# A change to a kernel

A Trainium2 kernel in raw Bass. Each change is traced through the code before it is run; then its result is given, and at the end why.

## The inputs

From the reference program:

~~~python
D_MODEL = 2048
BATCH = 1
SEQ = 256
DEPTH = 1
HEAD_DIM = 64
N_HEADS_SWA = 16
N_KV_SWA = 2
N_HEADS_FOX = 16
WINDOW = 128
BLOCK = 128
D_FF = 5632
CONV_WIDTH = 3
EPS = 1e-6
D_SWA = N_HEADS_SWA * HEAD_DIM
D_KV_SWA = N_KV_SWA * HEAD_DIM
D_FOX = N_HEADS_FOX * HEAD_DIM
D_MIX = D_SWA + D_FOX
D_IN = D_SWA + 2 * D_KV_SWA + 3 * D_FOX + N_HEADS_FOX
CTX_LEN = 256
GRID_W = 64
N_Q_HEADS = D_MODEL // (2 * HEAD_DIM)
N_KV_HEADS = N_Q_HEADS // 4
ATTN_WIDTH = N_Q_HEADS * HEAD_DIM
KV_WIDTH = N_KV_HEADS * HEAD_DIM
POOL_WINDOWS = (2, 4, 8, 16)
POOL_GROUPS = len(POOL_WINDOWS)
POOL_WIDTH = D_MODEL - ATTN_WIDTH
POOL_GROUP_DIM = POOL_WIDTH // POOL_GROUPS
MIX_WIDTH = ATTN_WIDTH + POOL_WIDTH
IN_WIDTH = ATTN_WIDTH + 2 * KV_WIDTH + POOL_WIDTH
D_FF_2 = 4 * D_MODEL
ROPE_BASE = 10000.0
N_MOD = 6
NEG_INF = -1e30
_drawn_inputs = setup_inputs
def setup_inputs(seed=0):
    out = dict(first_inputs(seed))
    for name, value in second_inputs(seed + 1).items():
        if name != "x":
            out[name + "_2"] = value
    return out
def setup_inputs(seed=0):
    import zlib
    import numpy as np
    out = dict(_drawn_inputs(seed))
    spreads = {}
    factors = {'conv_b': 3.515,
     'ctx_2': 6.005,
     'norm_attn_w_2': 8.0,
     'norm_mlp_w_2': 8.0,
     'b_ada_2': 2.928,
     'attn_sink_2': 8.0,
     'pool_scale_2': 4.858,
     'final_norm_w_2': 2.91}
    for name, (base, spread) in spreads.items():
        noise = np.random.default_rng([zlib.crc32(name.encode()), seed]).standard_normal(out[name].shape)
        drawn = base * np.exp(spread * noise) if base else spread * noise
        out[name] = __import__('jax').numpy.asarray(drawn.astype(out[name].dtype))
    for name, factor in factors.items():
        out[name] = (out[name] * factor).astype(out[name].dtype)
    return out
~~~

## The kernel

This version passes the check below. Parts that the changes do not touch are left out, as marked.

~~~python
from contextlib import ExitStack
import numpy as np
import concourse.bass as bass
from concourse import mybir
F32 = mybir.dt.float32
F32R = mybir.dt.float32r
ALU = mybir.AluOpType
ACT = mybir.ActivationFunctionType
AX_X = mybir.AxisListType.X
P = 128
TOK = 256
NB = TOK // P
D = 2048
# ... lines 14 to 16 left out
EPS = 1e-6
N = 512
CK = N // P
LOADK = 4
STEPK = 2
# ... lines 22 to 29 left out
W_IN2 = 2560
# ... lines 31 to 33 left out
GROUPS2 = 4
# ... lines 35 to 45 left out
PV = DH + 1
# ... lines 47 to 49 left out
FIRST_LOAD, FIRST_EVAC = {}, {}
_l = _e = 0
for _name, _n, _per in PHASES:
    FIRST_LOAD[_name], FIRST_EVAC[_name] = _l, _e
    _l += _n * _per
# ... lines 55 to 60 stand in the diff
    p = np.arange(P)[:, None]
    c = np.arange(TOK)[None, :]
# ... lines 63 to 84 left out
        lo, hi = np.clip(q - w // 2, 0, TOK), np.clip(q - w // 2 + w, 0, TOK)
        pool[:, g, :] = ((s >= lo) & (s < hi)) / (hi - lo).astype(np.float32) - (s == q)
    return t, np.ascontiguousarray(pool.reshape(NB, P, len(WINDOWS) * TOK).transpose(1, 0, 2))
def build(nc, a):
    ctx = ExitStack()
    base = (nc.sbuf_base + 63) // 64 * 64
    top = [base]
    at = {}
    def region(name, size):
        at[name] = top[0]
        top[0] += size
    KB_ = 1024
# ... lines 97 to 107 left out
    def place(name, shape, where, off=0, dt=F32):
        return nc.alloc_sbuf_tensor_at(name, shape, dt, offset=at[where] + off)
# ... lines 110 to 117 left out
    raw = place("raw", [P, 8, STEPK, N], "raw")
    w_hi = place("w_hi", [P, 4, STEPK, N], "whi", dt=F32R)
    w_lo = place("w_lo", [P, 4, STEPK, N], "wlo", dt=F32R)
    h_hi = place("h_hi", [P, KT, TOK], "h", dt=F32R)
    h_lo = place("h_lo", [P, KT, TOK], "h", 16 * KB_, F32R)
# ... lines 123 to 132 left out
    u_buf = place("u_buf", [P, NB, N], "tmp")
    conv = place("conv", [P, CK, TOK], "tmp", 4 * KB_)
# ... lines 135 to 157 left out
    pt2 = place("pt2", [P, 4, N], "tmp")
    tab2 = place("tab2", [P, C_END - C_MASK], "tmp", 8 * KB_)
# ... lines 160 to 165 stand in the diff
    junk = place("junk", [P, N], "tmp", 8 * KB_)
    stage = place("stage", [P, 7, P], "y", 4 * KB_)
    consts = small("consts", [P, P + 8])
    ident, qscale = consts[:, 0:P], consts[:, P:P + 8]
# ... lines 170 to 175 left out
    adac = small("adac", [P, 8, KT])
    silu = small("silu", [P, 2, KT])
    comb = small("comb", [P, KT])
# ... lines 179 to 181 left out
    ssq = small("ssq", [P, 8])
    xx = small("xx", [P, NB])
    dots = small("dots", [P, 2, NB, 4])
    sums = small("sums", [P, 4])
    unused = small("unused", [P, 1])
    rstd = small("rstd", [P, 4])
    rstdx = small("rstdx", [P, NB])
    rstdc = small("rstdc", [P, NB])
    sq = small("sq", [P, NB, 4])
# ... lines 191 to 203 left out
    G = ctx.enter_context(nc.psum_tensor("G", [P, 4, N], F32))
# ... lines 205 to 211 left out
    hi_ready, lo_ready, step_done = sem("hi_ready"), sem("lo_ready"), sem("step_done")
    bank_evac = sem("bank_evac")
    turned, up_read = sem("turned"), sem("up_read")
# ... lines 215 to 221 left out
    squared, mean_ready, root_ready, rstd_ready = sem("squared"), sem("mean_ready"), sem("root_ready"), sem("rstd_ready")
    xn_act, xn_dve, prep_turned, tmp_act, tmp_dve, prep_hi, h_ready = (
        sem("xn_act"), sem("xn_dve"), sem("prep_turned"), sem("tmp_act"), sem("tmp_dve"), sem("prep_hi"), sem("h_ready"))
    x_new, crossed, block_done = sem("x_new"), sem("crossed"), sem("block_done")
    vchain = sem("vchain")
    row_full, x_again, ctx_in, tab1_in, tab2_in, pool_in, final_in = (
        sem("row_full"), sem("x_again"), sem("ctx_in"), sem("tab1_in"), sem("tab2_in"), sem("pool_in"), sem("final_in"))
# ... lines 229 to 238 left out
    g_turned, g_copied, g_stored = sem("g_turned"), sem("g_copied"), sem("g_stored")
# ... lines 240 to 248 left out
    w_ada = tiles(a["w_ada_2"][0])
    def tokens(t):
# ... lines 251 to 267 stand in the diff
        return src.rearrange("p (g d) -> p g d", d=DH).unsqueeze(2).broadcast_to([P, n, 2, DH])
# ... lines 269 to 275 left out
    NARROW = 7
# ... lines 277 to 436 left out
    def _(act):
# ... lines 438 to 440 left out
        def square(src, total, out=junk):
            if taken[0]:
                act.wait_ge(squared, taken[0])
            act.activation(out[:], src, ACT.Square, accum_out=total).then_inc(squared, 1)
            taken[0] += 1
# ... lines 446 to 454 stand in the diff
            def scale(q):
                cols = slice(q * UCOLS, q * UCOLS + UCOLS)
                act.activation(dst[:, 0, cols], src[:, 0, cols], ACT.Copy, scale=r(q)).then_inc(xn_act, 1)
            return scale
        def high(name, q, gain, hi, k0=0):
# ... lines 460 to 468 left out
        def high_shifted(name, q, gain, shift, hi):
            act.wait_ge(prep_turned, PREP[name] + q + 1)
            if q >= 2:
                act.wait_ge(h_ready, PREP[name] + q - 1)
            for j in range(2):
                k = 2 * q + j
                ins = act.activation(split_tmp(q)[:, TOK * j:TOK * j + TOK], bank(q)[:, TOK * j:TOK * j + TOK], ACT.Identity,
                                     scale=gain[:, k:k + 1], bias=shift[:, k:k + 1])
# ... lines 477 to 487 stand in the diff
                if s + k < STEPS:
                    hi(s + k, d)
        def body(s, d=0, post=None, n=8):
            his(s + 3, 3, d)
            if post:
                post[0]()
            his(s + 6, 1, d)
            if post:
                post[1]()
            his(s + 7, n - 4, d)
        def evac(dst, parity, func=ACT.Copy, width=N, s=None, d=0, scaled=False):
# ... lines 499 to 505 left out
        s0 = 2 * FIRST_LOAD["in1"]
# ... lines 507 to 534 left out
        s0 = 2 * FIRST_LOAD["in1"]
# ... lines 536 to 608 left out
        s0 = 2 * FIRST_LOAD["out1"]
        scale = scale_rows(o1, o1, lambda q: rstd[:, q // 4 * NB:q // 4 * NB + 1])
# ... lines 611 to 647 left out
        def begin(s, high, scale=lambda q: None):
# ... lines 649 to 687 left out
        def y_squares(c):
            act.wait_ge(bank_evac, FIRST_EVAC["down1c"] + 2 * c + 2)
            squares(c, lambda b: y[:, b, c * N:c * N + N])
            act.wait_ge(crossed, c + 1)
            squares(c, lambda b: y[:, b, c * N:c * N + N], sums=dots[:, 0])
        def ctx_squares(g):
            squares(g, lambda b: cx[:, b, g * N:g * N + N], sums=sqc)
        ctx_scale = scale_rows(cx, cx, lambda q: rstdc[:, 0:1])
        def down_body(s, c):
# ... lines 697 to 729 stand in the diff
            if g == "a":
# ... lines 731 to 748 left out
            for c in range(1, 4):
                if n == 6:
# ... lines 751 to 772 stand in the diff
            dst = q2t[:, 4 * g:4 * g + 2, :] if g < 2 else k2t[:, 2 * (g - 2), :].rearrange("p (a n) -> p a n", a=2)
            act.activation(dst, tt((7 + g) % 2)[:, 0:2, :], ACT.Copy).then_inc(qk_act, 1)
# ... lines 775 to 825 left out
        s0 = 2 * FIRST_LOAD["out2"]
        for q in range(4):
            high("out2", q, None, h_hi)
        for q in range(4, UNITS):
            hi(s0 + q - 1)
            high("out2", q, gains[:, POOL_S:], h_hi, 8)
# ... lines 832 to 847 stand in the diff
                act.wait_ge(turned, u + 1 + du)
                act.wait_ge(a_ready, u + du)
                act.activation(conv[:], tt(0), ACT.Square).then_inc(up_read, 1)
            return square, lambda: None
        def group2(s, u, d, du, begun=False, last=False):
            for c in range(4):
                if c == 0 and begun:
                    his(s + 8, 3)
                else:
                    body(s + 8 * c, d, post2(u + c - 1, du) if c else None)
                up_evac(c, s + 8 * c + 8, d, ACT.Relu)
            for c in range(4):
                body(s + 32 + 8 * c, d, None if c else post2(u + 3, du))
                if last and c:
                    new_squares("final")(c - 1)
        group2(s0, u0, 0, 0, begun=True)
        with act.Fori(0, GROUPS2 - 2) as g:
# ... lines 865 to 875 stand in the diff
    @block.vector
    def _(dve):
        chain = [0]
        def link(ins):
            chain[0] += 1
            ins.then_inc(vchain, 1)
            dve.wait_ge(vchain, chain[0])
        def lo(s, d=0, width=N):
# ... lines 884 to 891 stand in the diff
        def ada_op(run, k, d=0, dt=0):
# ... lines 893 to 913 left out
        def ada_finish(q):
            dve.wait_ge(ada_summed, q + 2)
            part, bufs = ADA_ORDER[q]
            dve.tensor_tensor(adac[:, part, :], T[:, 3, 0:KT], bada[:, KT * part:KT * part + KT], ALU.add)
            if len(bufs) == 2:
# ... lines 919 to 934 stand in the diff
                cols = slice(q * UCOLS, q * UCOLS + UCOLS)
                for b in blocks:
                    ins = dve.tensor_scalar(dst[:, b, cols], src[:, b, cols], r(q, b), None, ALU.mult)
                ins.then_inc(xn_dve, 1)
            return scale
        def low(name, q, gain, hi, lo_out, k0=0):
            dve.wait_ge(prep_hi, PREP[name] + q + 1)
            if gain is None:
                ins = dve.tensor_tensor(pair_of(lo_out, q), bank(q), pair_of(hi, q).bitcast(F32), ALU.subtract)
            else:
                for j in range(2):
                    k = 2 * q + j
                    ins = dve.scalar_tensor_tensor(out=lo_out[:, k, :], in0=bank(q)[:, TOK * j:TOK * j + TOK],
# ... lines 948 to 953 stand in the diff
        dve.memset(ones_col[:], 1.0)
        dve.wait_ge(pre_turned, 1)
        dve.tensor_copy(premix[:], G[:, 3, 0:KT]).then_inc(pre_ready, 1)
        dve.wait_ge(pre_ready, 1)
        s0 = 2 * FIRST_LOAD["in1"]
# ... lines 959 to 1104 left out
        scale = scale_rows(o1, o1, lambda q, b: rstd[:, q // 4 * NB + b:q // 4 * NB + b + 1])
# ... lines 1106 to 1110 left out
        s0 = 2 * FIRST_LOAD["out1"]
# ... lines 1112 to 1124 left out
        def weighed(c, b):
            dve.tensor_tensor(y[:, b, c * N:c * N + N], G[:, 2 * (c % 2) + b, :], row[:, c * N:c * N + N],
                              ALU.mult).then_inc(bank_evac, 1)
# ... lines 1128 to 1145 left out
        def residual(q, z=None):
            cols = slice(q * UCOLS, q * UCOLS + UCOLS)
            for b in range(NB):
                src = y[:, b, cols] if z is None else z(b)
                ins = dve.scalar_tensor_tensor(out=x[:, b, cols], in0=src, scalar=rstd[:, b:b + 1], in1=x[:, b, cols],
                                               op0=ALU.mult, op1=ALU.add)
            ins.then_inc(x_new, 1)
# ... lines 1153 to 1176 left out
        def body(s, d=0, post=None, n=8, adas=(), k0=0):
            adas = list(adas)
            for k in range(k0, n):
                lo(s + 3 + k, d)
                if post and k == 2:
                    post[0]()
                elif post and k == 3:
                    post[1]()
                elif not post or k >= 4:
                    left = n - k if not post else n - max(k, 4)
                    for _ in range(-(-len(adas) // left)):
                        ada_op(*adas.pop(0))
# ... lines 1189 to 1211 left out
        def down_evac(c, e, d=0):
            dve.wait_ge(step_done, e + d)
            for b in range(NB):
                dve.tensor_tensor(y[:, b, c * N:c * N + N], y[:, b, c * N:c * N + N], G[:, 2 * (c % 2) + b, :],
                                  ALU.add).then_inc(bank_evac, 1)
# ... lines 1217 to 1231 stand in the diff
            if c == 1:
                los(s + 3, 3)
# ... lines 1234 to 1238 left out
            elif c == 2:
                los(s + 3, 3)
# ... lines 1241 to 1256 stand in the diff
            link(dve.tensor_tensor(dst[:], dst[:], gains[:, norm:norm + KT], ALU.mult))
        tile = 0
        for g, n, run_up, run_down, fin_up, fin_down in (("a", 8, 4, 5, None, 1), ("b", 8, 7, 8, 2, 3),
# ... lines 1260 to 1280 left out
            for c in range(4):
# ... lines 1282 to 1286 left out
                if n == 8 or c < 3:
# ... lines 1288 to 1322 stand in the diff
            cols = slice(DH * first, DH * (first + heads))
# ... lines 1324 to 1326 left out
            for s in range(2):
                ins = dve.tensor_tensor(rot5[:, :, :, s, :], qk5[:, :, :, 1 - s, :],
# ... lines 1329 to 1337 left out
        s0 = 2 * FIRST_LOAD["in2"]
# ... lines 1339 to 1381 left out
        s0 = 2 * FIRST_LOAD["out2"]
# ... lines 1383 to 1387 left out
        for c in range(4):
            if c == 0:
# ... lines 1390 to 1396 stand in the diff
                for b in range(NB):
# ... lines 1398 to 1416 stand in the diff
                dve.tensor_copy(a_hi[:, 4 * c:4 * c + 4, :], conv[:]).then_inc(a_first, 1)
                dve.wait_ge(a_first, u + 1 + du)
                dve.tensor_tensor(a_lo[:, 4 * c:4 * c + 4, :], conv[:], a_hi[:, 4 * c:4 * c + 4, :].bitcast(F32),
                                  ALU.subtract).then_inc(a_ready, 1)
            return lambda: None, split
        def group2(s, u, d, du, first=0, dk=0, dt=0, begun=False, last=False):
# ... lines 1423 to 1427 left out
            for c in range(4):
# ... lines 1429 to 1434 left out
                elif c < 3:
                    down_evac(c, s + 32 + 8 * c + 8, d)
                    dve.wait_ge(bank_evac, FIRST_EVAC["mlp2"] + 16 * GROUPS2 - 8 + 2 * c + 2)
                    gated(c)
# ... lines 1439 to 1454 stand in the diff
            ins = dve.tensor_tensor(x[:, :, cols], x[:, :, cols], y[:, :, cols], ALU.add)
            if c < 3:
                ins.then_inc(x_new, 1)
# ... lines 1458 to 1460 left out
        def weighed_out(cols, blocks):
            n = blocks.stop - blocks.start
            if cols.start == 0:
                dve.wait_ge(final_in, 16)
            dve.tensor_tensor(y[:, blocks, cols], x[:, blocks, cols],
                              final_row[:, cols].unsqueeze(1).broadcast_to([P, n, N]), ALU.mult)
        def g_row(half):
            dve.wait_ge(row_full, 64)
            dve.wait_ge(row_summed, half + 1)
            for c in (2 * half, 2 * half + 1):
                ins = dve.tensor_tensor(row[:, c * N:c * N + N], row[:, c * N:c * N + N], T[:, 2 + c % 2, :], ALU.add)
            ins.then_inc(row_added, 1)
            dve.wait_ge(row_added, half + 1)
        s0, u0 = 2 * FIRST_LOAD["mlp2"], UP0["mlp2"]
        dve.wait_ge(y_zero, 2)
        group2(s0, u0, 0, 0, begun=True)
# ... lines 1477 to 1484 stand in the diff
    @block.tensor
    def _(pe):
        def step(s, parity, acts, kt, first, last, ready=None, d=0, width=N):
            pe.wait_ge(hi_ready, s + 1 + d)
# ... lines 1489 to 1496 stand in the diff
                        ah, al = hi[:, kt + j, b * P:b * P + P], lo[:, kt + j, b * P:b * P + P]
# ... lines 1498 to 1502 left out
        def steps(s, k0, k1, parity, acts, ready, e=None, d=0, de=0, per=8, width=N):
            if k0 == 0 and e is not None and not (isinstance(e, int) and e <= 0):
                pe.wait_ge(bank_evac, e + de)
            for k in range(k0, k1):
                step(s + k, parity, acts, STEPK * k, k == 0, k == per - 1, ready(k), d, width)
        def prepped(name):
            return lambda k: (h_ready, PREP[name] + k + 1)
        H, A = [(h_hi, h_lo)], [(a_hi, a_lo)]
# ... lines 1511 to 1529 left out
        def begin(name, src, s, parity, ready):
            turns(name, src, 0, 3)
            steps(s, 0, 1, parity, H, ready)
            turns(name, src, 3, 5)
            steps(s, 1, 2, parity, H, ready)
            turns(name, src, 5, 7)
            steps(s, 2, 3, parity, H, ready)
            turns(name, src, 7, 8)
        def last_steps(s, acts, kt, ready):
# ... lines 1539 to 1542 left out
            for b in range(NB):
                for k in range(2):
                    for j in range(STEPK):
# ... lines 1546 to 1551 left out
                        mm = pe.matmul(G[:, 2 + b, :], al, wh, start=False, stop=last)
                    if b == 1:
# ... lines 1554 to 1559 stand in the diff
                               ones_col[:], start=True, stop=True)
            if q == 0 or c == len(accs(q)) - 1:
                mm.then_inc(ada_summed, 1)
# ... lines 1563 to 1584 left out
        s0, r = 2 * FIRST_LOAD["in1"], prepped("in1")
# ... lines 1586 to 1705 left out
        s0, e0, r = 2 * FIRST_LOAD["out1"], FIRST_EVAC["out1"], prepped("out1")
# ... lines 1707 to 1724 left out
        for g, n, fin_up, fin_down in (("a", 8, None, 1), ("b", 8, 2, 3), ("c", 6, None, 4)):
# ... lines 1726 to 1728 left out
            def ready(k, u0=u0):
                return a_ready, u0 + k + 1
# ... lines 1731 to 1746 left out
            with pe.Fori(0, n // 2 - 2) as i:
# ... lines 1748 to 1765 stand in the diff
        pe.wait_ge(bank_evac, e0 + 4)
# ... lines 1767 to 1844 left out
        s0, e0, r = 2 * FIRST_LOAD["out2"], FIRST_EVAC["out2"], prepped("out2")
        for q, more in enumerate(((4,), (5, 6), (7,))):
            steps(s0, q, q + 1, 0, H, r)
            for m in more:
                mix(m)
# ... lines 1850 to 1857 stand in the diff
                pe.wait_ge(row_added, half)
            for c in range(2):
# ... lines 1860 to 1862 left out
        s0, e0, u0, r = 2 * FIRST_LOAD["mlp2"], FIRST_EVAC["mlp2"], UP0["mlp2"], prepped("up2")
        def group2(s, e, u, d=0, de=0, du=0, begun=2, last=False):
            def ready(k):
                return a_ready, u + k // 2 + 1 + du
            if begun == 2:
                steps(s, 0, 2, 0, H, r, e - 2, d, de)
            for c in range(4):
# ... lines 1870 to 1874 left out
                turn_up(u + c, e + 2 * c + 2, d, du, de)
# ... lines 1876 to 1886 stand in the diff
    ctx.close()
# ... lines 1888 to 1905 left out
~~~

## The check

Each version is built for the chip and then run in the instruction-level simulator with its race detector on. The run must end, and the outputs must be finite and agree with the reference within bounds. A version can fail by a data race, a semaphore race, a deadlock, NaN or inf, wrong values, a read of memory that it has not written, or a refusal by the build. The simulator fills memory that was never written with NaN and refuses most reads of bytes that still belong to an earlier tile.

## Change 1, to the kernel above

~~~diff
--- before.py
+++ after.py
@@ -55,6 +55,16 @@
     _e += 2 * _n + (2 if _name == "in2" else 0)
 LOADS = _l
 STEPS = 2 * LOADS
+IN2, OUT2, UP2 = (2 * FIRST_LOAD[n] for n in ("in2", "out2", "mlp2"))
+SLOT = {s: s % 4 for s in range(STEPS)}
+SLOT |= {IN2 - 6 + k: ("in2", k) for k in range(2)} | {IN2 + 4 + k: ("in2", k) for k in range(2)}
+SLOT |= {UP2 - 8 + k: ("act", k) for k in range(4)} | {UP2 + 4 + k: ("act", k) for k in range(2)}
+SLOT |= {STEPS - 8 + k: ("h", k) for k in range(4)}
+BEFORE, _last = {}, {}
+for _s in range(STEPS):
+    BEFORE[_s] = _last.get(SLOT[_s])
+    _last[SLOT[_s]] = _s
+PARTS = ((0, 0), (0, 1), (0, 2), (1, 0), (1, 1), (1, 2), (0, 3), (1, 3))
 UP0 = {"up1a": 0, "up1b": 8, "up1c": 16, "mlp2": 22}
 def constants():
     t = np.zeros((P, C_END), np.float32)
@@ -160,6 +170,11 @@
     rot = place("rot", [P, 20, DH], "tmp", 13 * KB_)
     MASK2, COS2, SIN2 = 0, C_COS - C_MASK, C_SIN - C_MASK
     dup1 = place("dup1", [P, NB, 2, 2, DH], "x")
+    in2_spare = ([place("in2_hi0", [P, STEPK, N], "act", 12 * KB_, F32R)[:], place("in2_hi1", [P, STEPK, N], "ada", 20 * KB_, F32R)[:]],
+                 [place("in2_lo0", [P, STEPK, N], "act", 28 * KB_, F32R)[:],
+                  place("in2_lo1", [P, NB, W_IN2], "ada", dt=F32R)[:, :, 0:N]])
+    act_spare = place("act_hi", [P, 4, STEPK, N], "act", dt=F32R), place("act_lo", [P, 4, STEPK, N], "act", 16 * KB_, F32R)
+    h_spare = place("spare_hi", [P, 4, STEPK, N], "h", dt=F32R), place("spare_lo", [P, 4, STEPK, N], "h", 16 * KB_, F32R)
     dup2 = place("dup2", [P, 2 * NB, KV2, 2, DH], "tmp")
     cx = p2[:, :, N:]
     final_row = place("final_row", [P, D], "ada")
@@ -251,17 +266,30 @@
         return t[0].rearrange("(b p) n -> p b n", p=P)
     C_C, C_CTX, PRE_MIX, GRP, PRE_FFN, NORM_A, NORM_M, POOL_S = [16 * i for i in range(8)]
     PREP = {"in1": 0, "out1": 8, "up1": 16, "in2": 24, "ctx": 32, "out2": 40, "up2": 48}
-    NORMED = {"out1": 0, "ctx": 8, "in2": 16, "up2": 24}
+    NORMED = {"out1": 0, "ctx": 8, "in2": 16, "up2": 20}
     SHIFTED = {"in2": 0, "ctx": 8, "up2": 16}
     X_NEW = {"up1": 0, "in2": 8, "out2": 16, "final": 21}
-    STAT = {"in1": 0, "out1a": 1, "out1b": 2, "y1": 3, "up1": 4, "ctx": 5, "y2": 6, "in2": 7, "up2": 8, "final": 9}
-    SQUARED = {"in1": 8, "out1a": 12, "out1b": 16, "y1": 24, "up1": 32, "ctx": 48, "y2": 55, "in2": 56, "up2": 64, "final": 72}
+    STAT = {"in1": 0, "out1a": 1, "out1b": 2, "y1": 3, "up1": 4, "ctx": 5, "y2_0": 6, "in2_0": 7, "y2_1": 8, "in2_1": 9,
+            "up2_0": 10, "up2_1": 11, "final_0": 12, "final_1": 13}
+    SQUARED = {"in1": 8, "out1a": 12, "out1b": 16, "y1": 24, "up1": 32, "ctx": 44, "y2_0": 53, "in2_0": 54, "y2_1": 55,
+               "in2_1": 56, "up2_0": 63, "up2_1": 64, "final_0": 71, "final_1": 72}
     UNITS = 8
     UCOLS = 2 * P
     def bank(q):
         return T[:, q % 4, :]
     def split_tmp(q):
         return conv[:, 2 * (q % 2):2 * (q % 2) + 2, :].rearrange("p a b -> p (a b)")
+    def halves(s):
+        kind, k = SLOT[s] if isinstance(SLOT[s], tuple) else ("w", SLOT[s])
+        if kind == "in2":
+            return in2_spare[0][k], in2_spare[1][k]
+        hi, lo = {"w": (w_hi, w_lo), "act": act_spare, "h": h_spare}[kind]
+        return hi[:, k], lo[:, k]
+    def part_of(t, u):
+        b, c = PARTS[u]
+        return t[:, 4 * c:4 * c + 4, b * P:b * P + P]
+    def split_part(u):
+        return conv[:, 2 * (u % 2):2 * (u % 2) + 2, :].rearrange("p a (c n) -> p (a c) n", n=P)
     def pair_of(t, q):
         return t[:, 2 * q:2 * q + 2, :].rearrange("p a b -> p (a b)")
     def twice(src, n):
@@ -446,9 +474,9 @@
         def squares(g, src, out=junk, sums=sq):
             for b in range(NB):
                 square(src(b), sums[:, b, g:g + 1], out)
-        def root(name, at=0):
+        def root(name, at=0, n=NB):
             act.wait_ge(mean_ready, STAT[name] + 1)
-            act.activation(ssq[:, 4 + at:4 + at + NB], ssq[:, at:at + NB], ACT.Sqrt).then_inc(root_ready, 1)
+            act.activation(ssq[:, 4 + at:4 + at + n], ssq[:, at:at + n], ACT.Sqrt).then_inc(root_ready, 1)
         def sqrt_table():
             act.activation(unused[:], ones_col[:], ACT.Sqrt)
         def scale_rows(src, dst, r):
@@ -477,11 +505,22 @@
             ins.then_inc(tmp_act, 1)
             act.wait_ge(tmp_act, SHIFTED[name] + q + 1)
             act.activation(pair_of(hi, q), split_tmp(q), ACT.Copy).then_inc(prep_hi, 1)
+        def high_part(name, u, gain, shift):
+            act.wait_ge(prep_turned, PREP[name] + u + 1)
+            if u >= 2:
+                act.wait_ge(h_ready, PREP[name] + u - 1)
+            for j in range(4):
+                k = 4 * PARTS[u][1] + j
+                ins = act.activation(split_part(u)[:, j, :], bank(u)[:, P * j:P * j + P], ACT.Identity,
+                                     scale=gain[:, k:k + 1], bias=shift[:, k:k + 1])
+            ins.then_inc(tmp_act, 1)
+            act.wait_ge(tmp_act, SHIFTED[name] + u + 1)
+            act.activation(part_of(h_hi, u), split_part(u), ACT.Copy).then_inc(prep_hi, 1)
         def hi(s, d=0, width=N):
             act.wait_ge(raw_full[s % 8], 32 * (s // 8 + 1) + d * 4)
-            if s >= 4:
-                act.wait_ge(step_done, s - 3 + d)
-            act.activation(w_hi[:, s % 4, :, 0:width], raw[:, s % 8, :, 0:width],
+            if BEFORE[s] is not None:
+                act.wait_ge(step_done, BEFORE[s] + 1 + d)
+            act.activation(halves(s)[0][:, :, 0:width], raw[:, s % 8, :, 0:width],
                            ACT.Copy).then_inc(hi_ready, 1)
         def his(s, n, d=0):
             for k in range(n):
@@ -697,33 +736,31 @@
             if c == 1:
                 his(s + 3, 3)
                 y_squares(0)
-                his(s + 6, 3)
+                act.wait_ge(ctx_in, 16)
+                hi(s + 6)
+                ctx_squares(0)
+                hi(s + 7)
+                ctx_squares(1)
+                hi(s + 8)
             elif c == 2:
-                act.wait_ge(ctx_in, 16)
                 hi(s + 3)
-                ctx_squares(0)
+                ctx_squares(2)
                 hi(s + 4)
-                ctx_squares(1)
+                ctx_squares(3)
                 hi(s + 5)
                 y_squares(1)
+                root("ctx")
                 hi(s + 6)
-                ctx_squares(2)
-                hi(s + 7)
-                ctx_squares(3)
-                hi(s + 8)
-            else:
-                hi(s + 3)
-                root("ctx")
-                hi(s + 4)
                 act.wait_ge(rstd_ready, STAT["ctx"] + 1)
                 for q in range(4):
                     ctx_scale(q)
-                hi(s + 5)
-                y_squares(2)
-                hi(s + 6)
+                hi(s + 7)
                 for q in range(4, UNITS):
                     ctx_scale(q)
-                hi(s + 7)
+                hi(s + 8)
+            else:
+                his(s + 3, 3)
+                y_squares(2)
         tile = 0
         for g, n in zip("abc", UPS1):
             s0, u0 = 2 * FIRST_LOAD["up1" + g], UP0["up1" + g]
@@ -751,22 +788,43 @@
                     down_body(s0 + per * c, c)
                 else:
                     body(s0 + per * c, n=per)
-        act.wait_ge(bank_evac, FIRST_EVAC["in2"] - 1)
-        square(y[:, 0, 3 * N:4 * N], sq[:, 0, 3:4])
-        act.wait_ge(crossed, 4)
-        square(u_buf[:, 0, :], dots[:, 0, 0, 3:4])
-        act.wait_ge(bank_evac, FIRST_EVAC["in2"])
-        square(y[:, 1, 3 * N:4 * N], sq[:, 1, 3:4])
-        act.wait_ge(crossed, 5)
-        square(u_buf[:, 1, :], dots[:, 0, 1, 3:4])
-        root("y2")
-        root("in2")
-        scale = scale_rows(x, y, lambda q: rstdx[:, 0:1])
-        act.wait_ge(rstd_ready, STAT["in2"] + 1)
-        def in2_scale(q):
-            act.wait_ge(x_new, X_NEW["in2"] + q + 1)
-            scale(q)
-        begin(2 * FIRST_LOAD["in2"], lambda q: high_shifted("in2", q, comb, adac[:, 0, :], h_hi), in2_scale)
+        def y2_squares(b):
+            act.wait_ge(bank_evac, FIRST_EVAC["in2"] - 1 + b)
+            square(y[:, b, 3 * N:4 * N], sq[:, b, 3:4])
+            act.wait_ge(crossed, 4 + b)
+            square(u_buf[:, b, :], dots[:, 0, b, 3:4])
+        def in2_scale(u):
+            cols = slice(PARTS[u][1] * N, PARTS[u][1] * N + N)
+            act.wait_ge(x_new, X_NEW["in2"] + u + 1)
+            act.activation(y[:, 0, cols], x[:, 0, cols], ACT.Copy, scale=rstdx[:, 0:1]).then_inc(xn_act, 1)
+        def in2_high(u):
+            high_part("in2", u, comb, adac[:, 0, :])
+        y2_squares(0)
+        root("y2_0", 0, 1)
+        hi(IN2)
+        root("in2_0", 0, 1)
+        act.wait_ge(rstd_ready, STAT["in2_0"] + 1)
+        in2_scale(0)
+        in2_scale(1)
+        in2_high(0)
+        hi(IN2 + 1)
+        in2_scale(2)
+        y2_squares(1)
+        in2_high(1)
+        hi(IN2 + 2)
+        root("y2_1", 1, 1)
+        in2_high(2)
+        root("in2_1", 1, 1)
+        his(IN2 + 3, 2)
+        in2_high(3)
+        hi(IN2 + 5)
+        in2_scale(6)
+        in2_high(4)
+        in2_high(5)
+        in2_high(6)
+        hi(IN2 + 6)
+        in2_high(7)
+        hi(IN2 + 7)
         s0 = 2 * FIRST_LOAD["in2"]
         def turned_qk(g):
             act.wait_ge(qk_turned, 7 + g + 1)
@@ -832,16 +890,38 @@
         for c in range(4):
             if c == 0:
                 his(s0 + 7, 4)
+            elif c < 3:
+                body(s0 + 8 * c)
             else:
-                if c == 3:
-                    sqrt_table()
-                body(s0 + 8 * c, n=7 if c == 3 else 8)
+                sqrt_table()
+                his(s0 + 8 * c + 3, 5)
+            if c:
                 new_squares("out2")(c - 1)
-        for b in range(NB):
-            act.wait_ge(x_new, X_NEW["out2"] + 3 + b + 1)
+        def x_square(name, b):
+            act.wait_ge(x_new, X_NEW[name] + 3 + b + 1)
             square(x[:, b, 3 * N:4 * N], sq[:, b, 3:4])
-        root("up2")
-        begin(2 * FIRST_LOAD["mlp2"], lambda q: high_shifted("up2", q, comb, adac[:, 3, :], h_hi))
+        def up2_high(u):
+            high_part("up2", u, comb, adac[:, 3, :])
+        x_square("out2", 0)
+        root("up2_0", 0, 1)
+        up2_high(0)
+        hi(UP2)
+        up2_high(1)
+        hi(UP2 + 1)
+        up2_high(2)
+        hi(UP2 + 2)
+        x_square("out2", 1)
+        root("up2_1", 1, 1)
+        hi(UP2 + 3)
+        up2_high(3)
+        hi(UP2 + 4)
+        up2_high(4)
+        hi(UP2 + 5)
+        up2_high(5)
+        up2_high(6)
+        hi(UP2 + 6)
+        up2_high(7)
+        hi(UP2 + 7)
         s0, u0 = 2 * FIRST_LOAD["mlp2"], UP0["mlp2"]
         def post2(u, du):
             def square():
@@ -865,11 +945,9 @@
             group2(s0 + 64, u0 + 4, g * 64, g * 4)
         group2(s0 + 64 * (GROUPS2 - 1), u0 + 4 * (GROUPS2 - 1), 0, 0, last=True)
         for b in range(NB):
-            act.wait_ge(x_new, X_NEW["final"] + 3 + b + 1)
-            square(x[:, b, 3 * N:4 * N], sq[:, b, 3:4])
-        root("final")
-        act.wait_ge(rstd_ready, STAT["final"] + 1)
-        for b in range(NB):
+            x_square("final", b)
+            root(f"final_{b}", b, 1)
+            act.wait_ge(rstd_ready, STAT[f"final_{b}"] + 1)
             for c in (1, 3):
                 act.activation(y[:, b, c * N:c * N + N], y[:, b, c * N:c * N + N], ACT.Copy,
                                scale=rstdx[:, b:b + 1]).then_inc(out_act, 1)
@@ -884,8 +962,9 @@
             if s >= STEPS:
                 return
             dve.wait_ge(hi_ready, s + 1 + d)
-            dve.tensor_tensor(w_lo[:, s % 4, :, 0:width], raw[:, s % 8, :, 0:width],
-                              w_hi[:, s % 4, :, 0:width].bitcast(F32), ALU.subtract).then_inc(lo_ready, 1)
+            whole, rest = halves(s)
+            dve.tensor_tensor(rest[:, :, 0:width], raw[:, s % 8, :, 0:width],
+                              whole[:, :, 0:width].bitcast(F32), ALU.subtract).then_inc(lo_ready, 1)
         def los(s, n, d=0):
             for k in range(n):
                 lo(s + k, d)
@@ -919,16 +998,17 @@
                 dve.tensor_tensor(adac[:, 6 + part, :], T[:, 3, KT:2 * KT], bada[:, KT * part:KT * part + KT], ALU.add)
             dve.memset(ones_again[:], 1.0).then_inc(ada_col, 1)
             dve.wait_ge(ada_col, q + 1)
-        def root(name, dst, width=D, at=0, parts=slice(0, 4), keep=None, sums=sq, meanwhile=None):
-            k, cols = STAT[name], slice(at, at + NB)
+        def root(name, dst, width=D, at=0, parts=slice(0, 4), keep=None, sums=sq, meanwhile=None, blocks=slice(0, NB)):
+            k, n = STAT[name], blocks.stop - blocks.start
+            cols = slice(at, at + n)
             dve.wait_ge(squared, SQUARED[name])
             raw_sums = ssq[:, cols] if keep is None else keep
-            link(dve.tensor_reduce(raw_sums, sums[:, :, parts], AX_X, ALU.add))
+            link(dve.tensor_reduce(raw_sums, sums[:, blocks, parts], AX_X, ALU.add))
             dve.tensor_scalar(ssq[:, cols], raw_sums, 1.0 / width, EPS, ALU.mult, ALU.add).then_inc(mean_ready, 1)
             if meanwhile is not None:
                 meanwhile()
             dve.wait_ge(root_ready, k + 1)
-            dve.reciprocal(dst, ssq[:, 4 + at:4 + at + NB]).then_inc(rstd_ready, 1)
+            dve.reciprocal(dst, ssq[:, 4 + at:4 + at + n]).then_inc(rstd_ready, 1)
             dve.wait_ge(rstd_ready, k + 1)
         def scale_rows(src, dst, r, blocks=(1,)):
             def scale(q):
@@ -948,6 +1028,9 @@
                                                    scalar=gain[:, k - k0:k - k0 + 1], in1=hi[:, k, :].bitcast(F32),
                                                    op0=ALU.mult, op1=ALU.subtract)
             ins.then_inc(h_ready, 1)
+        def low_part(name, u):
+            dve.wait_ge(prep_hi, PREP[name] + u + 1)
+            dve.tensor_tensor(part_of(h_lo, u), split_part(u), part_of(h_hi, u).bitcast(F32), ALU.subtract).then_inc(h_ready, 1)
         def low_shifted(name, q, hi, lo_out):
             dve.wait_ge(prep_hi, PREP[name] + q + 1)
             dve.tensor_tensor(pair_of(lo_out, q), split_tmp(q), pair_of(hi, q).bitcast(F32), ALU.subtract).then_inc(h_ready, 1)
@@ -1217,15 +1300,15 @@
         def times_row(c):
             if c == 0:
                 dve.wait_ge(row_full, 32)
-            dve.wait_ge(squared, SQUARED["up1"] + (2, 10, 18)[c])
+            dve.wait_ge(squared, SQUARED["up1"] + (2, 14, 18)[c])
             cols = slice(c * N, c * N + N)
             dve.tensor_tensor(y[:, :, cols], y[:, :, cols], row[:, cols].unsqueeze(1).broadcast_to([P, NB, N]),
                               ALU.mult).then_inc(crossed, 1)
             dve.wait_ge(crossed, c + 1)
             for b in range(NB):
                 cross(c, b, y[:, b, cols])
-        def cross(c, b, z):
-            link(dve.tensor_tensor_reduce(out=conv[:, 0:2, :].rearrange("p a b -> p (a b)"), in0=z, in1=x[:, b, c * N:c * N + N],
+        def cross(c, b, z, out=conv[:, 0:2, :].rearrange("p a b -> p (a b)")):
+            link(dve.tensor_tensor_reduce(out=out, in0=z, in1=x[:, b, c * N:c * N + N],
                                           scale=2.0, scalar=0.0, op0=ALU.mult, op1=ALU.add,
                                           accum_out=dots[:, 1, b, c:c + 1]))
         def down_body(s, c):
@@ -1241,16 +1324,17 @@
                 times_row(1)
                 dve.wait_ge(g_turned, 1)
                 dve.tensor_copy(grow[:], T[0:16, 3, 0:P]).then_inc(g_copied, 1)
-                los(s + 6, 3)
-            else:
-                lo(s + 3)
                 root("ctx", rstdc[:], sums=sqc)
-                los(s + 4, 2)
-                times_row(2)
                 lo(s + 6)
-                for q in range(UNITS):
+                for q in range(4):
                     ctx_scale(q)
                 lo(s + 7)
+                for q in range(4, UNITS):
+                    ctx_scale(q)
+                lo(s + 8)
+            else:
+                los(s + 3, 3)
+                times_row(2)
         ctx_scale = scale_rows(cx, cx, lambda q, b: rstdc[:, b:b + 1])
         def combine(dst, norm, part):
             link(dve.tensor_scalar(dst[:], adac[:, part, :], 1.0, None, ALU.add))
@@ -1288,35 +1372,77 @@
                     down_evac(c, s0 + per * c + per)
                 if c == 0 and fin_down is not None:
                     ada_finish(fin_down)
-        for b in range(NB):
+        def y2_sum(b):
             if b == 0:
                 dve.wait_ge(block_done, 2)
             else:
-                dve.wait_ge(step_done, 2 * FIRST_LOAD["in2"])
+                dve.wait_ge(step_done, IN2)
             dve.tensor_tensor(y[:, b, 3 * N:4 * N], y[:, b, 3 * N:4 * N], G[:, 2 + b, :], ALU.add).then_inc(bank_evac, 1)
             dve.wait_ge(bank_evac, FIRST_EVAC["in2"] - NB + b + 1)
             dve.tensor_tensor(u_buf[:, b, :], y[:, b, 3 * N:4 * N], row[:, 3 * N:4 * N], ALU.mult).then_inc(crossed, 1)
             dve.wait_ge(crossed, 3 + b + 1)
-            cross(3, b, u_buf[:, b, :])
-        root("y2", rstd[:, 0:NB])
-        dve.wait_ge(squared, SQUARED["in2"])
-        r = rstd[:, 0:NB]
-        link(dve.tensor_reduce(sums[:], dots[:].rearrange("p k b c -> p (k b) c"), AX_X, ALU.add))
-        for more in (sums[:, NB:2 * NB], xx[:]):
-            for b in range(NB):
-                ins = dve.scalar_tensor_tensor(out=sums[:, b:b + 1], in0=sums[:, b:b + 1], scalar=r[:, b:b + 1],
-                                               in1=more[:, b:b + 1], op0=ALU.mult, op1=ALU.add)
-            link(ins)
-        dve.tensor_scalar(ssq[:, 0:NB], sums[:, 0:NB], D * EPS, 1.0 / D, ALU.max, ALU.mult).then_inc(mean_ready, 1)
-        dve.wait_ge(root_ready, STAT["in2"] + 1)
-        dve.reciprocal(rstdx[:], ssq[:, 4:4 + NB]).then_inc(rstd_ready, 1)
-        dve.wait_ge(rstd_ready, STAT["in2"] + 1)
-        def in2_rows(q):
-            residual(q, (lambda b: u_buf[:, b, (q - 6) * UCOLS:(q - 5) * UCOLS]) if q >= 6 else None)
-            dve.wait_ge(x_new, X_NEW["in2"] + q + 1)
-            in2_scale(q)
-        in2_scale = scale_rows(x, y, lambda q, b: rstdx[:, b:b + 1])
-        begin(2 * FIRST_LOAD["in2"], in2_rows, lambda q: low_shifted("in2", q, h_hi, h_lo))
+        def y2_cross(b):
+            cross(3, b, u_buf[:, b, :], G[:, 1, :])
+        def y2_root(b, meanwhile=None):
+            root(f"y2_{b}", rstd[:, b:b + 1], at=b, blocks=slice(b, b + 1), meanwhile=meanwhile)
+        def in2_root(b, meanwhile=None):
+            name, mine = f"in2_{b}", slice(b, b + 1)
+            dve.wait_ge(squared, SQUARED[name])
+            link(dve.tensor_reduce(sums[:].rearrange("p (k b) -> p k b", b=NB)[:, :, b], dots[:, :, b, :], AX_X, ALU.add))
+            for more in (sums[:, NB + b:NB + b + 1], xx[:, mine]):
+                link(dve.scalar_tensor_tensor(out=sums[:, mine], in0=sums[:, mine], scalar=rstd[:, mine],
+                                              in1=more, op0=ALU.mult, op1=ALU.add))
+            dve.tensor_scalar(ssq[:, mine], sums[:, mine], D * EPS, 1.0 / D, ALU.max, ALU.mult).then_inc(mean_ready, 1)
+            if meanwhile is not None:
+                meanwhile()
+            dve.wait_ge(root_ready, STAT[name] + 1)
+            dve.reciprocal(rstdx[:, mine], ssq[:, 4 + b:4 + b + 1]).then_inc(rstd_ready, 1)
+            dve.wait_ge(rstd_ready, STAT[name] + 1)
+        def in2_rows(u):
+            b, c = PARTS[u]
+            cols = slice(c * N, c * N + N)
+            z = y[:, b, cols] if c < 3 else u_buf[:, b, :]
+            dve.scalar_tensor_tensor(out=x[:, b, cols], in0=z, scalar=rstd[:, b:b + 1], in1=x[:, b, cols],
+                                     op0=ALU.mult, op1=ALU.add).then_inc(x_new, 1)
+            dve.wait_ge(x_new, X_NEW["in2"] + u + 1)
+            if b:
+                scale_part(u)
+        def scale_part(u):
+            b, c = PARTS[u]
+            cols = slice(c * N, c * N + N)
+            dve.tensor_scalar(y[:, b, cols], x[:, b, cols], rstdx[:, b:b + 1], None, ALU.mult).then_inc(xn_dve, 1)
+        def in2_low(u):
+            low_part("in2", u)
+        y2_sum(0)
+        y2_cross(0)
+        y2_root(0)
+        in2_root(0)
+        in2_rows(0)
+        lo(IN2)
+        in2_rows(1)
+        in2_low(0)
+        lo(IN2 + 1)
+        in2_rows(2)
+        y2_sum(1)
+        in2_low(1)
+        lo(IN2 + 2)
+        y2_cross(1)
+        y2_root(1, lambda: in2_low(2))
+        in2_root(1, lambda: lo(IN2 + 3))
+        in2_rows(3)
+        lo(IN2 + 4)
+        in2_rows(4)
+        in2_low(3)
+        lo(IN2 + 5)
+        in2_rows(5)
+        in2_low(4)
+        in2_rows(6)
+        in2_low(5)
+        in2_rows(7)
+        in2_low(6)
+        lo(IN2 + 6)
+        in2_low(7)
+        lo(IN2 + 7)
         cos = tab2[:, COS2:COS2 + 2 * DH].rearrange("p (b d) -> p b d", b=NB)
         sin = tab2[:, SIN2:SIN2 + 2 * DH].rearrange("p (b r s d) -> p b r s d", b=NB, r=2, s=2)
         def rotate(b, first, heads, done):
@@ -1390,7 +1516,7 @@
                 los(s0 + 7, 4)
                 dve.wait_ge(row_full, 48)
             else:
-                los(s0 + 8 * c + 3, 7 if c == 3 else 8)
+                los(s0 + 8 * c + 3, 5 if c == 3 else 8)
             cols = slice(c * N, c * N + N)
             if c < 3:
                 dve.wait_ge(step_done, s0 + 8 * c + 8)
@@ -1398,19 +1524,45 @@
                     weighed(c, b)
                 dve.wait_ge(bank_evac, FIRST_EVAC["out2"] + 2 * c + 2)
                 dve.tensor_tensor(x[:, :, cols], x[:, :, cols], y[:, :, cols], ALU.add).then_inc(x_new, 1)
+        combine(comb, NORM_M, 4)
+        def x_sum(b):
+            cols = slice(3 * N, 4 * N)
+            if b == 0:
+                dve.wait_ge(block_done, 3)
             else:
-                combine(comb, NORM_M, 4)
-                for b in range(NB):
-                    if b == 0:
-                        dve.wait_ge(block_done, 3)
-                    else:
-                        dve.wait_ge(step_done, s0 + 32)
-                    weighed(c, b)
-                    dve.wait_ge(bank_evac, FIRST_EVAC["out2"] + 6 + b + 1)
-                    dve.tensor_tensor(x[:, b, cols], x[:, b, cols], y[:, b, cols], ALU.add).then_inc(x_new, 1)
-        root("up2", rstdx[:])
-        begin(2 * FIRST_LOAD["mlp2"], scale_rows(x, y, lambda q, b: rstdx[:, b:b + 1], (0, 1)),
-              lambda q: low_shifted("up2", q, h_hi, h_lo))
+                dve.wait_ge(step_done, UP2)
+            weighed(3, b)
+            dve.wait_ge(bank_evac, FIRST_EVAC["out2"] + 6 + b + 1)
+            dve.tensor_tensor(x[:, b, cols], x[:, b, cols], y[:, b, cols], ALU.add).then_inc(x_new, 1)
+        def up2_low(u):
+            low_part("up2", u)
+        x_sum(0)
+        root("up2_0", rstdx[:, 0:1], blocks=slice(0, 1))
+        scale_part(0)
+        scale_part(1)
+        scale_part(2)
+        up2_low(0)
+        lo(UP2)
+        up2_low(1)
+        lo(UP2 + 1)
+        up2_low(2)
+        lo(UP2 + 2)
+        x_sum(1)
+        root("up2_1", rstdx[:, 1:2], at=1, blocks=slice(1, 2), meanwhile=lambda: lo(UP2 + 3))
+        scale_part(3)
+        scale_part(4)
+        up2_low(3)
+        lo(UP2 + 4)
+        scale_part(5)
+        up2_low(4)
+        lo(UP2 + 5)
+        scale_part(6)
+        up2_low(5)
+        scale_part(7)
+        up2_low(6)
+        lo(UP2 + 6)
+        up2_low(7)
+        lo(UP2 + 7)
         def post2(u, c, du):
             def split():
                 dve.wait_ge(up_read, u + 1 + du)
@@ -1439,16 +1591,6 @@
                     weighed_out(cols, slice(0, NB))
                 else:
                     gated(c)
-                    for b in range(NB):
-                        if b == 0:
-                            dve.wait_ge(block_done, 4)
-                        else:
-                            dve.wait_ge(step_done, STEPS)
-                        weighed(c, b)
-                        dve.wait_ge(bank_evac, FIRST_EVAC["mlp2"] + 16 * GROUPS2 - 1 + b)
-                        dve.tensor_tensor(x[:, b, cols], x[:, b, cols], y[:, b, cols], ALU.add).then_inc(x_new, 1)
-                        dve.wait_ge(x_new, X_NEW["final"] + 3 + b + 1)
-                        weighed_out(cols, slice(b, b + 1))
         def gated(c):
             cols = slice(c * N, c * N + N)
             link(dve.tensor_tensor(y[:, :, cols], y[:, :, cols], row[:, cols].unsqueeze(1).broadcast_to([P, NB, N]), ALU.mult))
@@ -1477,8 +1619,18 @@
         with dve.Fori(0, GROUPS2 - 2) as g:
             group2(s0 + 64, u0 + 4, g * 64, g * 4, 8, g * 8, g * 4)
         group2(s0 + 64 * (GROUPS2 - 1), u0 + 4 * (GROUPS2 - 1), 0, 0, 8 * (GROUPS2 - 1), last=True)
-        root("final", rstdx[:])
         for b in range(NB):
+            cols = slice(3 * N, 4 * N)
+            if b == 0:
+                dve.wait_ge(block_done, 4)
+            else:
+                dve.wait_ge(step_done, STEPS)
+            weighed(3, b)
+            dve.wait_ge(bank_evac, FIRST_EVAC["mlp2"] + 16 * GROUPS2 - 1 + b)
+            dve.tensor_tensor(x[:, b, cols], x[:, b, cols], y[:, b, cols], ALU.add).then_inc(x_new, 1)
+            dve.wait_ge(x_new, X_NEW["final"] + 3 + b + 1)
+            weighed_out(cols, slice(b, b + 1))
+            root(f"final_{b}", rstdx[:, b:b + 1], at=b, blocks=slice(b, b + 1))
             for c in (0, 2):
                 dve.tensor_scalar(y[:, b, c * N:c * N + N], y[:, b, c * N:c * N + N], rstdx[:, b:b + 1], None,
                                   ALU.mult).then_inc(out_ready, 1)
@@ -1489,8 +1641,9 @@
             pe.wait_ge(lo_ready, s + 1 + d)
             if ready is not None:
                 pe.wait_ge(*ready)
+            whole, rest = halves(s)
             for j in range(STEPK):
-                wh, wl = w_hi[:, s % 4, j, 0:width], w_lo[:, s % 4, j, 0:width]
+                wh, wl = whole[:, j, 0:width], rest[:, j, 0:width]
                 for n, (hi, lo) in enumerate(acts):
                     for b in range(NB):
                         out = G[:, 2 * (parity if n == 0 else 1) + b, 0:width]
@@ -1554,6 +1707,58 @@
                         mm.then_inc(step_done, 1)
                 if b == 0:
                     mm.then_inc(block_done, 1)
+        def block_steps(s, ks, b, parity, acts, last, ready=None, between=lambda k: None):
+            hi, lo = acts
+            for k in ks:
+                if b == 0:
+                    pe.wait_ge(hi_ready, s + k + 1)
+                    pe.wait_ge(lo_ready, s + k + 1)
+                if ready is not None:
+                    pe.wait_ge(*ready(k))
+                whole, rest = halves(s + k)
+                for j in range(STEPK):
+                    ah, al = (t[:, STEPK * k + j, b * P:b * P + P] for t in (hi, lo))
+                    out = G[:, 2 * parity + b, :]
+                    pe.matmul(out, ah, whole[:, j, :], start=k == 0 and j == 0, stop=False)
+                    pe.matmul(out, ah, rest[:, j, :], start=False, stop=False)
+                    mm = pe.matmul(out, al, whole[:, j, :], start=False, stop=k == last and j == STEPK - 1)
+                if b == 1:
+                    mm.then_inc(step_done, 1)
+                elif k == last:
+                    mm.then_inc(block_done, 1)
+                between(k)
+        def last_chunk(s, n, acts, e, ready, between=lambda k: None):
+            pe.wait_ge(bank_evac, e)
+            block_steps(s, range(n), 0, 1, acts, n - 1, ready)
+            block_steps(s, range(n), 1, 1, acts, n - 1, None, between)
+        def turn_part(name, u):
+            b, c = PARTS[u]
+            if name == "in2" and b == 0:
+                pe.wait_ge(xn_act, NORMED[name] + c + 1)
+            elif name == "in2":
+                pe.wait_ge(xn_dve, NORMED[name] + c + 1)
+            else:
+                pe.wait_ge(xn_dve, NORMED[name] + u + 1)
+            if u >= 4:
+                pe.wait_ge(h_ready, PREP[name] + u - 3)
+            for j in range(4):
+                mm = pe.transpose(bank(u)[:, P * j:P * j + P], y[:, b, (4 * c + j) * P:(4 * c + j + 1) * P], ident)
+            mm.then_inc(prep_turned, 1)
+        def first_chunk(name, s, turned):
+            def part(b):
+                return lambda k: (h_ready, PREP[name] + PARTS.index((b, k // 2)) + 1)
+            def blocks(b, ks, *parts):
+                block_steps(s, ks, b, 0, H[0], 7, part(b))
+                for u in parts:
+                    turn_part(name, u)
+            blocks(0, (0, 1), *((2,) if turned < 3 else ()))
+            blocks(0, (2, 3))
+            blocks(0, (4,), 3)
+            blocks(0, (5,), 4, 5)
+            blocks(1, (0, 1), 6)
+            blocks(1, (2, 3), 7)
+            blocks(1, (4, 5))
+            steps(s, 6, 8, 0, H, lambda k: (h_ready, PREP[name] + UNITS))
         def ada_part(q, c, out):
             for t in range(KT):
                 mm = pe.matmul(out[:, t:t + 1], accs(q)[c][:, t // 8, (t % 8) * P:(t % 8 + 1) * P],
@@ -1748,18 +1953,18 @@
                 up_pair(s0 + 16, e0 + 4, u0 + 2, i * 16, i * 4, i * 2)
             up_pair(s0 + 8 * n - 16, e0 + 2 * n - 4, u0 + n - 2, 0, 0, 0, tail=True)
             for c in range(4):
-                steps(sd + per * c, 2 if c == 0 else 0, 4 if n == 6 and c == 3 else per, c % 2, A, ready, ed + 2 * (c - 1), per=per)
                 if n == 6 and c == 3:
-                    last_steps(sd + 22, A[0], 8, ready)
+                    pe.wait_ge(g_copied, 1)
+                    last_chunk(sd + 18, 6, A[0], ed + 4, ready, lambda k: turn_part("in2", k - 4) if k >= 4 else None)
+                else:
+                    steps(sd + per * c, 2 if c == 0 else 0, per, c % 2, A, ready, ed + 2 * (c - 1), per=per)
                 if c == 0 and fin_down is not None:
                     ada_sum(fin_down)
                 if c == 1 and g == "c":
                     pe.wait_ge(ada_col, 5)
                     pe.transpose(T[0:KT, 3, 0:P], adac[:, 2, :], ident).then_inc(g_turned, 1)
-        pe.wait_ge(g_copied, 1)
         s0, e0, r = 2 * FIRST_LOAD["in2"], FIRST_EVAC["in2"], prepped("in2")
-        begin("in2", y, s0, 0, r)
-        steps(s0, 3, 8, 0, H, r)
+        first_chunk("in2", s0, 2)
         for q in range(UNITS):
             turn("ctx", cx, q)
             step(s0 + 8 + q, 1, H, STEPK * q, q == 0, q == 7, None)
@@ -1850,8 +2055,7 @@
         steps(s0, 3, 8, 0, H, r)
         steps(s0 + 8, 0, 8, 1, H, r)
         steps(s0 + 16, 0, 8, 0, H, r, e0 + 2)
-        steps(s0 + 24, 0, 6, 1, H, r, e0 + 4)
-        last_steps(s0 + 30, H[0], 12, r)
+        last_chunk(s0 + 24, 8, H[0], e0 + 4, r, lambda k: turn_part("up2", k - 3) if 3 <= k < 6 else None)
         def row_sum(half):
             pe.wait_ge(ada_used, ADA_END[ADA_RUNS[ADA_LAST][0]])
             if half:
@@ -1876,11 +2080,12 @@
             for c in range(4):
                 if last and c < 2:
                     row_sum(c)
-                steps(s + 32 + 8 * c, 2 if c == 0 else 0, 6 if last and c == 3 else 8, c % 2, A, ready, e + 8 + 2 * (c - 1), d, de)
-            if last:
-                last_steps(s + 62, A[0], 12, ready)
-        begin("up2", y, s0, 0, r)
-        group2(s0, e0, u0, begun=3)
+                if last and c == 3:
+                    last_chunk(s + 56, 8, A[0], e + 12, ready)
+                else:
+                    steps(s + 32 + 8 * c, 2 if c == 0 else 0, 8, c % 2, A, ready, e + 8 + 2 * (c - 1), d, de)
+        first_chunk("up2", s0, 3)
+        group2(s0, e0, u0, begun=8)
         with pe.Fori(0, GROUPS2 - 2) as g:
             group2(s0 + 64, e0 + 16, u0 + 4, g * 64, g * 16, g * 4)
         group2(s0 + 64 * (GROUPS2 - 1), e0 + 16 * (GROUPS2 - 1), u0 + 4 * (GROUPS2 - 1), last=True)
~~~

### Trace

1. The hunks in order.
 - Tables: `SLOT` and `BEFORE` replace the `s % 4` weight slots, and `PARTS` is new.
 - Spare views go over regions `act`, `ada` and `h`.
 - `NORMED`, `STAT` and `SQUARED` are renumbered, with per-block names such as `in2_0`.
 - Helpers: `halves`, `part_of`, `split_part`. ACT `root` gains `n`; `high_part` is added; `hi` waits on `BEFORE`.
 - ACT down1c: context squares and scales move earlier. ACT in2, up2 and final tails are split by block.
 - DVE: `lo`, `root`, `low_part`, the `times_row` thresholds, `cross` with an `out`, the ctx order, then the in2, out2, up2 and final sequences.
 - PE: `step` reads `halves`; `block_steps`, `last_chunk`, `turn_part` and `first_chunk` are new and replace `last_steps`/`begin` at the three ends.

2. Slots. Does a chunk whose block 0 runs first have enough of them? For down1c's last chunk, steps IN2-6 and IN2-5 go to `in2` slots 0 and 1, and IN2-4..IN2-1 to the four ordinary slots: six slots for six steps. IN2..IN2+3 then give `BEFORE` = IN2-4..IN2-1, IN2+4 gives IN2-6, IN2+5 gives IN2-5, and IN2+6 gives IN2+2. In the last MLP chunk STEPS-8..-5 go to `h` with `BEFORE` None. ACT has by then passed `hi(STEPS-9)`, which waits for step_done STEPS-11, and the last up step reading `h_hi` ends at STEPS-32. Enough slots, and the `h` reuse is ordered.

3. Spare places. `in2_hi0` is act bytes 12–16 KiB. Group c's down phase uses 12 tiles of 1 KiB, 0–12 KiB. `in2_lo1` takes columns 0:512 of the 2560-wide pattern in `ada`. If `p2` has that place, `cx = p2[:, :, N:]` is beside it. The `p2` placement and the DMAs into `ada` are left out, so no fault can be shown here.

4. Squares, run by hand from 32. y_squares(0) gives 34, then 36; ctx 0..3 give 38, 40, 42, 44; y_squares(1) gives 46, 48; y_squares(2) gives 50, 52. `times_row` waits for 34, 46, 50, matching (2,14,18); ctx waits for 44. Next y 53, cross 54, y 55, cross 56. Three out2 pairs reach 62, then 63 and 64; final 71 and 72. All agree with `SQUARED`.

5. Normalised parts. ACT scales u = 0, 1, 2, 6: xn_act 17..20. DVE scales u = 3, 4, 5, 7: xn_dve 17..20. `turn_part` waits for `NORMED + c + 1`, which hits these, and up2 then starts at 20. Consistent.

6. `cross(3, b, u_buf, G[:, 1, :])` writes PSUM bank 1 from VectorE in fp32. The Trainium skill's PSUM page allows 4-byte VectorE writes and calls a bank shared at once by two engines an error. PE's down chunk 3 writes banks 2 and 3. PE returns to bank 1 in `blocks(1, ...)`, needing h_ready 24+3+1 = 28, which `in2_low(3)` raises after both crosses on DVE. The two engines stay apart.

7. Now the in2 hand-over, starting with part 0. ACT: `y2_squares(0)`, root y2_0, `hi(IN2)` (step_done IN2-3, block 1's k=2), root in2_0, scales 0 and 1. DVE reaches `in2_rows(1)` with x_new 10 and `lo(IN2)`. PE turns part 0 after k=4 on xn_act 17, so `in2_high(0)` gives prep_hi 25 and `in2_low(0)` h_ready 25. This trip runs.

8. Middle trips. DVE runs `in2_rows(2)` (x_new 11) ahead of `y2_sum(1)`, which needs step_done IN2; PE completes k=5. ACT does `in2_scale(2)`, `y2_squares(1)`, `in2_high(1)`, `hi(IN2 + 2)`, root y2_1, `in2_high(2)`. DVE's `y2_root(1, lambda: in2_low(2))` waits for prep_hi 27, and PE's turn of part 2 needs only xn_act 19 and h_ready 25 for its steps. ACT goes on to root in2_1 and hi IN2+3, IN2+4; DVE to `in2_rows(3)`, x_new 12, xn_dve 17, and `lo(IN2 + 4)`. No cycle yet.

9. Part 3. PE finishes block 0's k=4 and turns part 3: prep_turned 28. ACT `in2_high(3)` gives prep_hi 28. DVE has done `in2_rows(4)` (x_new 13), takes `in2_low(3)`, then `lo(IN2 + 5)` once ACT's `hi(IN2 + 5)` is done, whose wait is step_done IN2-4. Then `in2_rows(5)`: x_new 14, xn_dve 19.

10. Does ACT's next instruction get what it waits for? After `hi(IN2 + 5)` ACT has:
 `in2_scale(6)`
 `in2_high(4)`
 The first does `act.wait_ge(x_new, X_NEW["in2"] + u + 1)` = 8+6+1 = 15. x_new stands at 14 after `in2_rows(5)`. The fifteenth increment is `in2_rows(6)` on DVE.

11. DVE's order after `lo(IN2 + 5)` is:
 `in2_rows(5)`
 `in2_low(4)`
 `in2_rows(6)`
 `in2_low(4)` opens with `dve.wait_ge(prep_hi, PREP[name] + u + 1)` = 24+4+1 = 29. prep_hi stands at 28. The twenty-ninth increment is the final copy in ACT's `in2_high(4)`, queued behind `in2_scale(6)`.

12. Can anything else raise either count? PE increments neither. The other x_new writers, `x_sum` and the out2 and final additions, lie further down DVE's queue; the eight earlier ones are the base of 8. Base 24 of prep_hi is spent by in1, out1 and up1. Waits on each engine block its own stream, and nothing skips ahead. ACT waits for DVE's `in2_rows(6)`, DVE waits for ACT's `in2_high(4)`. PE can turn parts 4 and 5, but part 6 needs xn_act 20, from that same blocked scale.

13. The remaining places, briefly. In up2 DVE scales every part itself and ACT has no scale between its highs, so this cycle has no twin there. In the final tail, ACT square b waits for x_new 20+b and DVE supplies it before `root`; ordered. These come after the stall anyway.

14. Weighing. The unseen `ada` loads could hold a race, but no printed line shows one. The cycle between `in2_scale(6)` and `in2_low(4)` is fixed by queue order and exact counts, on every schedule. The forecast is a hang at the start of in2, with x_new at 14 and prep_hi at 28.

Verdict before the run: it deadlocks (chance of passing: 3 in 100).

### Result

The version deadlocked.

~~~text
DeadlockException: Deadlock detected!
simulate(): machine quiescent with 8 timeline(s) still parked — deadlock:
  Core 0: ACT waits for DVE, DVE waits for ACT.
  The program has branches, so an instruction said to be still to come may never run.
  Core 0: ACT is stuck at I-4493 (Activation, kernel.py:799): x_new (Sem155) is 14 and must be >= 15. DVE I-7907 (TensorScalarPtr, kernel.py:1405) would add 1, but comes 1 instruction after I-7906, where DVE is stuck; 11 more instructions would add to it.
  Core 0: DVE is stuck at I-7906 (TensorTensor, kernel.py:1033): prep_hi (Sem153) is 28 and must be >= 29. ACT I-4501 (Activation, kernel.py:518) would add 1, but comes 6 instructions after I-4493, where ACT is stuck; 27 more instructions would add to it.
  Core 0: PE is stuck at I-15361 (EventSemaphore, just before kernel.py:1745): xn_act (Sem148) is 19 and must be >= 20. ACT I-4493 (Activation, kernel.py:799) would add 1, but ACT is stuck at it.
  Core 0: PL is stuck at I-2461 (DMACopy, kernel.py:447): h_ready (Sem154) is 28 and must be >= 40. DVE I-7906 (TensorTensor, kernel.py:1033) would add 1, but DVE is stuck at it; 27 more instructions would add to it.
  Core 0: SP is stuck at I-1136 (DMACopy, kernel.py:324): lo_ready (Sem121) is 374 and must be >= 375. DVE I-7917 (TensorTensor, kernel.py:966) would add 1, but comes 7 instructions after I-7906, where DVE is stuck; 257 more instructions would add to it.
~~~

## Trying a fix

Steps 10 to 12 name it: ACT waits at x_new 14 for 15, DVE at prep_hi 28 for 29. Step 13 misses another cycle: `first_chunk` runs up2's k = 4 and 5 before turning parts 3 and 4, yet ACT queues `hi(UP2 + 4)` and `hi(UP2 + 5)` behind those parts' highs.

~~~diff
--- before.py
+++ after.py
@@ -819,6 +819,6 @@
         in2_high(3)
         hi(IN2 + 5)
+        in2_high(4)
         in2_scale(6)
-        in2_high(4)
         in2_high(5)
         in2_high(6)
@@ -1753,7 +1753,7 @@
                     turn_part(name, u)
             blocks(0, (0, 1), *((2,) if turned < 3 else ()))
-            blocks(0, (2, 3))
-            blocks(0, (4,), 3)
-            blocks(0, (5,), 4, 5)
+            blocks(0, (2, 3), 3)
+            blocks(0, (4,), 4, 5)
+            blocks(0, (5,))
             blocks(1, (0, 1), 6)
             blocks(1, (2, 3), 7)
~~~

`in2_high(4)` now raises prep_hi to 29 before ACT asks for x_new 15. Part 3 is turned before k = 4 and part 4 before k = 5, which frees up2; in2 supplies xn_dve 17, 18 and 19 without those steps. No count, place or total of increments changes. The weight left is on unseen `ada` loads, whose races the hang may have hidden. Chance of passing: 71 in 100.

The patched version passed the check.

The run confirms that both waits close and finds no race, though not on a chip. The swap on ACT cures the reported cycle. No run showed the up2 cycle, and neither hunk ran alone, so the PE hunk's need rests on the code. In in2 that hunk swaps order: k = 4 now queues behind part 3's turn and k = 5 behind those of parts 4 and 5, which by the code in2 did not need.

## Why change 1 failed

An engine's stream stops at an unmet wait, so the increment that ends a wait may not stand behind an instruction that waits, directly or through other engines, for something the waiter does only after that wait. The code and the message give this rule. In up2 the waiter is PE, which passes `hi_ready` and `lo_ready` before a turn. Before the change each engine took these phases through its `begin`. A chip would hang too: the Trainium skill's page on debugging hangs lists unsatisfiable waits as a cause.

The trace in hindsight. The trace's forecast of a hang was right, and steps 10 to 12 decided it.
Step 13 clears up2 wrongly: "this cycle has no twin there" holds only for the cycle through ACT's scale. Part 3's turn stands behind k = 4, which waits for lo_ready UP2+5, whose `lo(UP2 + 4)` sits behind `up2_low(3)`: another deadlock, by the code, which the first one hid. Its "waits for x_new 20+b" is also false; final asks 21+3+b+1 = 25+b.
Step 2, "step_done STEPS-11": `hi(STEPS-9)` waits for STEPS-12; its conclusion stands.
Step 8, "needs only xn_act 19 and h_ready 25": the block steps before that turn also wait for hi_ready and lo_ready up to IN2+2, which are reached.
Step 3 rested on left-out placements and loads. The patched version keeps the spare places and passed, so the check found no fault in them.

To carry over. When a phase is hand-interleaved over ACT, DVE and PE, write each queue in order and check that no increment a wait needs stands behind an instruction that waits, directly or through other engines, for something the waiter does only after that wait. Include the weight-split waits that PE passes before each transpose, and redo this for each phase that shares a PE helper.
